# A change to a kernel

A Trainium2 kernel in Tile. Each change is traced through the code before it is run; then its result is given, and at the end why.

## The inputs

From the reference program:

~~~python
D_MODEL = 1024
BATCH = 1
SEQ = 256
DEPTH = 4
DEC_BATCH = 1
DEC_SEQ = 64
PAST_LEN = 256
CHUNK = 64
N_MIXERS = 3
N_RET = (DEPTH + 2) // 3
N_POOL = (DEPTH + 1) // 3
N_ATT = DEPTH // 3
D_FF = 2816
EPS = 1e-6
RET_HEADS = 4
RET_DK = D_MODEL // RET_HEADS
RET_DV = 2 * D_MODEL // RET_HEADS
ROPE_BASE = 10000.0
POOL_WINDOWS = (2, 4, 8, 16)
POOL_GROUPS = 4
POOL_GC = D_MODEL // POOL_GROUPS
POOL_BUF = 15
ATT_HEADS = 16
ATT_HD = D_MODEL // ATT_HEADS
LEFT_CHUNKS = 8
BAND_ROWS = LEFT_CHUNKS * CHUNK
REL_MIN = -(CHUNK - 1)
REL_MAX = 256
REL_SIZE = REL_MAX - REL_MIN + 1
NEG_INF = -1e30
kernel_name = 'hybrid_streaming_encoder_step'
F32 = jnp.float32
_drawn_inputs = setup_inputs
def setup_inputs(seed: int = 0) -> dict:
    key = jax.random.key(seed)
    ks = jax.random.split(key, 26)
    def nrm(k, shape, scale):
        return jax.random.normal(k, shape, F32) * scale
    wc = min(BAND_ROWS, PAST_LEN)
    d = D_MODEL
    return {
        'x_prompt': nrm(ks[0], (BATCH, SEQ, d), 1.0),
        'x_sample': nrm(ks[1], (DEC_BATCH, DEC_SEQ, d), 1.0),
        'c_prompt': nrm(ks[2], (BATCH, d), 1.0),
        'c_sample': nrm(ks[3], (DEC_BATCH, d), 1.0),
        'state_ret': nrm(ks[4], (N_RET, DEC_BATCH, RET_HEADS, RET_DK, RET_DV), 0.5),
        'state_pool': nrm(ks[5], (N_POOL, DEC_BATCH, POOL_BUF, d), 1.0),
        'cache_att_k': nrm(ks[6], (N_ATT, DEC_BATCH, wc, ATT_HEADS, ATT_HD), 1.0),
        'cache_att_v': nrm(ks[7], (N_ATT, DEC_BATCH, wc, ATT_HEADS, ATT_HD), 1.0),
        'norm_g': 1.0 + nrm(ks[8], (DEPTH, 3, d), 0.02),
        'ada_w': nrm(ks[9], (DEPTH, d, 9 * d), 0.5 * d ** -0.5),
        'ada_b': nrm(ks[10], (DEPTH, 9 * d), 0.02),
        'ffn1_w_in': nrm(ks[11], (DEPTH, d, 2 * D_FF), d ** -0.5),
        'ffn1_w_out': nrm(ks[12], (DEPTH, D_FF, d), D_FF ** -0.5),
        'ffn2_w_in': nrm(ks[13], (DEPTH, d, 2 * D_FF), d ** -0.5),
        'ffn2_w_out': nrm(ks[14], (DEPTH, D_FF, d), D_FF ** -0.5),
        'ret_w_in': nrm(ks[15], (N_RET, d, 6 * d), d ** -0.5),
        'ret_w_out': nrm(ks[16], (N_RET, 2 * d, d), (2 * d) ** -0.5),
        'ret_gn_g': 1.0 + nrm(ks[17], (N_RET, RET_HEADS, RET_DV), 0.02),
        'pool_w': nrm(ks[18], (N_POOL, POOL_GROUPS, POOL_GC, POOL_GC), POOL_GC ** -0.5),
        'pool_b': nrm(ks[19], (N_POOL, d), 0.02),
        'pool_scale': 1.0 + nrm(ks[20], (N_POOL, d), 0.02),
        'att_w_qkv': nrm(ks[21], (N_ATT, d, 3 * d), d ** -0.5),
        'att_w_o': nrm(ks[22], (N_ATT, d, d), d ** -0.5),
        'att_q_g': 1.0 + nrm(ks[23], (N_ATT, ATT_HD), 0.02),
        'att_k_g': 1.0 + nrm(ks[24], (N_ATT, ATT_HD), 0.02),
        'att_rel_bias': nrm(ks[25], (N_ATT, ATT_HEADS, REL_SIZE), 0.5),
    }
def setup_inputs(seed=0):
    import zlib
    import numpy as np
    out = dict(_drawn_inputs(seed))
    spreads = {}
    factors = {'cache_att_k': 2.8, 'ret_gn_g': 8.0, 'pool_b': 4.746, 'pool_scale': 8.0, 'att_q_g': 8.0}
    for name, (base, spread) in spreads.items():
        noise = np.random.default_rng([zlib.crc32(name.encode()), seed]).standard_normal(out[name].shape)
        drawn = base * np.exp(spread * noise) if base else spread * noise
        out[name] = __import__('jax').numpy.asarray(drawn.astype(out[name].dtype))
    for name, factor in factors.items():
        out[name] = (out[name] * factor).astype(out[name].dtype)
    return out
~~~

## The kernel

This version passes the check below. Parts that the changes do not touch are left out, as marked.

~~~python
import heapq
from collections import deque
from contextlib import ExitStack
import numpy as np
import concourse.bass as bass
import concourse.tile as tile
from concourse import mybir
from concourse._compat import with_exitstack
F32 = mybir.dt.float32
F32R = mybir.dt.float32r
I32 = mybir.dt.int32
AF = mybir.ActivationFunctionType
ALU = mybir.AluOpType
AX = mybir.AxisListType
PSUM = bass.MemoryType.PSUM
P = 128
D = 1024
KT = D // P
NP_, NS = 256, 64
NT = NP_ + NS
SEQS = ((0, NP_), (NP_, NT))
TOKT = ((0, 128), (128, 256), (256, 320))
NB = NT + 2
NPOOL = NB + 16
DEPTH = 4
DFF = 2816
FT = DFF // P
EPS = 1e-6
RH, RDK, RDV = 4, 256, 512
WINDOWS = (2, 4, 8, 16)
NBUF = 15
NPAIR = 8
HD = 64
REL_MIN, REL_MAX = -63, 256
NEG = -1e30
GAMMA = [1.0 - 2.0 ** (-5.0 - h) for h in range(RH)]
SUBS = []
for _i in range(DEPTH):
    SUBS += [("ffn1", _i), (("ret", "pool", "att")[_i % 3], _i), ("ffn2", _i)]
PE_STEP=1
ROOM_IN = {"ffn": 0.4, "ret": 0.1, "poo": 0.0, "att": 0.0}
# ... lines 42 to 47 stand in the diff
    out = []
    if kind in ("ffn1", "ffn2"):
        wi, wo = kind + "_w_in", kind + "_w_out"
        for m in range(FT):
            for kt in range(KT):
                out.append((wi, layer, kt, m * P))
                out.append((wi, layer, kt, DFF + m * P))
        for m in range(KT):
            for kt in range(FT):
                out.append((wo, layer, kt, m * P))
    elif kind == "ret":
        for h in range(RH):
            for base, n, w in ((0, 2, RDK), (D, 2, RDK), (2 * D, 4, RDV), (4 * D, 4, RDV)):
                for m in range(n):
                    for kt in range(KT):
                        out.append(("ret_w_in", j, kt, base + h * w + m * P))
        out += [("ret_w_out", j, kt, m * P) for m, kt in out_order(4 * RH, 12)]
    elif kind == "pool":
        for g in range(4):
            for kt in range(2):
                for m in range(2):
                    out.append(("pool_w", (j, g), kt, m * P))
    else:
        for hp, part in att_columns():
            for base in ((0, D), (2 * D,))[part]:
                for kt in range(KT):
                    out.append(("att_w_qkv", j, kt, base + hp * P))
        out += [("att_w_o", j, kt, m * P) for m, kt in out_order(NPAIR, 6)]
    return out
def out_order(nk, early):
    out = [(m, kt) for kts in (range(early), range(early, nk)) for m in range(4) for kt in kts]
# ... lines 79 to 86 stand in the diff
    starts, n = [], 0
    for kind, layer in subs:
        starts.append(n)
        n += len(sub_tiles(kind, layer)) // 8
    return starts, n
def ada_plan(subs):
    starts, total = chunk_starts(subs)
    due, room = {}, [0.0] * total
    for n, (kind, layer) in enumerate(subs):
# ... lines 96 to 108 left out
    for v in order:
        if got[due[v] - 2] >= done + KT:
            for t in range(KT):
                done += 1
                c = max(1, int(np.searchsorted(got, done - 1e-6)) - 1)
                plan.setdefault(c, []).append(("d", v, t))
        else:
            on_pe.append(v)
    at = 1.0
    for i, v in enumerate(on_pe):
        rest = min((due[u] - 2 - at) / (KT / PE_STEP * (k + 1)) for k, u in enumerate(on_pe[i:]))
        for kt in range(0, KT, PE_STEP):
            plan.setdefault(int(at), []).append(("a", v, kt))
            at += max(0.0, rest)
    return plan
def ada_layout(subs):
    return {v: what for todo in ada_plan(subs).values() for what, v, _ in todo} | {0: "a", 1: "a"}
class Consts:
    def __init__(self):
        self.at, self.parts, self.n = {}, [], 0
    def add(self, name, a):
        a = np.asarray(a, np.float32).reshape(P, -1)
        self.at[name] = (self.n, self.n + a.shape[1])
        self.parts.append(a)
        self.n += a.shape[1]
def constants():
    c = Consts()
    c.add("ident", np.eye(P))
# ... lines 137 to 139 left out
    c.add("blk", blk)
    c.add("ones", np.ones((P, 1)))
    own = (np.arange(P) >= NP_ - NPOOL + P) & (np.arange(P) < NT - NPOOL + P)
    c.add("own", own)
    c.add("rest", ~own)
    return c
def tables():
    c = Consts()
    half = RDK // 2
    inv = np.float32(10000.0) ** (-np.arange(half, dtype=np.float32) / np.float32(half))
    ang = np.arange(NT, dtype=np.float32)[None, :] * inv.astype(np.float32)[:, None]
    c.add("cos", np.cos(ang.astype(np.float64)))
    c.add("sin", np.sin(ang.astype(np.float64)))
# ... lines 153 to 156 left out
    c.add("dec", dec)
    kd = np.stack([g[:, :, 0] ** (255 - np.arange(P)[:, None]), g[:, :, 0] ** (127 - np.arange(P)[:, None]),
                   g[:, :, 0] ** np.maximum(63 - np.arange(P)[:, None], 0)], axis=2) / 16.0
    c.add("kdec", kd)
    c.add("qdec", np.broadcast_to(g ** (np.arange(NS) + 1.0)[None, None, :], (P, RH, NS)))
    return c
def windows():
    out = np.zeros((P, 4, 448))
    for g, w in enumerate(WINDOWS):
# ... lines 166 to 170 left out
        for i in range(NS):
            c = 384 + i
            for p in range(i - w + 1, i + 1):
                row = first + NP_ + p if p >= 0 else first + NB + NBUF + p
# ... lines 175 to 177 left out
CONSTS, TABLES = constants(), tables()
class Stream:
    def __init__(self, k, subs):
        self.k, self.nc = k, k.nc
        self.plan = ada_plan(subs)
        _, self.total = chunk_starts(subs)
# ... lines 184 to 186 left out
        for n in range(self.total):
            todo = self.plan.get(n, [])
            if n + AHEAD < self.total:
                self.units.append(("m", n + AHEAD))
# ... lines 191 to 196 left out
        for _ in range(NRAW):
            self.load()
    def load(self):
# ... lines 200 to 203 left out
        t = self.k.raw.tile([P, 1024], F32, tag="raw", name="raw")
        src = self.k.wmain[u[1]] if u[0] == "m" else self.k.wada[u[1], u[2]]
        self.nc.sync.dma_start(out=t, in_=src)
        self.loaded.append((u, t))
# ... lines 208 to 211 left out
    def split_hi(self, c):
        if c < self.total:
            t = self.take(("m", c))
            hi = self.k.split.tile([P, 1024], F32R, tag="hi", name="hi")
            self.nc.scalar.activation(out=hi, in_=t, func=AF.Copy)
            self.split_t[c] = [hi, t]
    def split_lo(self, c):
        if c < self.total:
            hi, t = self.split_t[c]
            lo = self.k.split.tile([P, 1024], F32R, tag="lo", name="lo")
            self.nc.vector.tensor_tensor(out=lo, in0=t, in1=hi.bitcast(F32), op=ALU.subtract)
            self.load()
            self.split_t[c][1] = lo
    def next_tile(self):
        return self.next_tiles(1)
    def next_tiles(self, n):
# ... lines 228 to 242 left out
        hi, lo = self.split_t[self.chunk]
        s = slice(self.pos * P, (self.pos + n) * P)
        self.pos += n
        return hi[:, s], lo[:, s]
class Kernel:
    def __init__(self, ctx, tc, a, subs):
        self.tc, self.nc, self.a = tc, tc.nc, a
        self.subs = subs
# ... lines 251 to 264 stand in the diff
            t = one.tile(shape, F32, tag=name, name=name)
            self.nc.sync.dma_start(out=t, in_=a[name])
            return t
        nc = self.nc
        self.ct = load("ct", [P, KT, 2])
        self.x = load("xt", [P, KT, NT])
# ... lines 271 to 275 left out
        def load_late():
            tab = load("tab", [P, TABLES.n])
            self.vecs = load("vecs", [P, 52])
            def const(name, *dims):
                lo, hi = TABLES.at[name]
                ap = tab[:, lo:hi]
# ... lines 282 to 284 left out
            self.qdec = const("qdec", RH, NS)
# ... lines 286 to 288 left out
        self.xh = one.tile([P, KT, NPOOL], F32R, tag="xh", name="xh")
        self.xl = one.tile([P, KT, NPOOL], F32R, tag="xl", name="xl")
        self.rx = one.tile([P, NPOOL], F32, tag="rx", name="rx")
        self.acc = one.tile([P, 384], F32, tag="acc", name="acc")
        self.cpad = one.tile([P, KT, 32], F32, tag="cpad", name="cpad")
        nc.vector.memset(self.rx, 1.0)
        nc.vector.memset(self.acc, 0.0)
        nc.vector.memset(self.cpad, 0.0)
        self.modv = {}
        self.ada_ps = None
    def mm3(self, out, hi, lo, xh, xl, start, stop):
        t = self.nc.tensor
# ... lines 301 to 319 stand in the diff
        v = self.nc.vector
        y = self.small.tile([P, n], F32, tag=f"y{n}", name="y")
        hm = self.small.tile([P, n], F32, tag=f"hm{n}", name="hm")
        t = self.small.tile([P, n], F32, tag=f"nt{n}", name="nt")
        v.tensor_scalar(out=y.bitcast(I32), in0=m.bitcast(I32), scalar1=-0.5, scalar2=1597463007.0,
                        op0=ALU.mult, op1=ALU.add)
        v.tensor_scalar(out=hm, in0=m, scalar1=-0.5, scalar2=None, op0=ALU.mult)
        for _ in range(3):
            v.tensor_tensor(out=t, in0=y, in1=hm, op=ALU.mult)
            v.tensor_tensor(out=t, in0=t, in1=y, op=ALU.mult)
            v.scalar_tensor_tensor(out=y, in0=t, scalar=1.5, in1=y, op0=ALU.add, op1=ALU.mult)
        return y
    def at(self, delay, f):
        self.queued += 1
        heapq.heappush(self.queue, (self.now + delay, self.queued, f))
    def after_norm(self, delay, f):
        self.at(max(delay, self.rx_at - self.now), f)
# ... lines 337 to 343 left out
    def ada_pe(self, v, kts):
        nc = self.nc
        for kt in kts:
# ... lines 347 to 353 left out
        if kts[-1] == KT - 1:
            tr = self.small.tile([P, KT, 32], F32, tag="adat", name="adat", bufs=1)
# ... lines 356 to 358 left out
    def ada_dve(self, v, i):
# ... lines 360 to 363 left out
        for s in range(2):
            nc.vector.scalar_tensor_tensor(out=self.junk, in0=t, scalar=1.0, in1=self.cb[:, s], op0=ALU.mult,
                                           op1=ALU.mult, accum_out=self.modv[v][:, i, s:s + 1])
# ... lines 367 to 369 left out
    def ada_end(self, v, o, src):
# ... lines 371 to 373 left out
        tt.tensor_tensor(out=o, in0=src, in1=self.ada_b[:, v].to_broadcast(dims), op=ALU.add)
        kind = self.subs[n][0]
        if what == 1:
            tt.scalar_tensor_tensor(out=o, in0=o, scalar=1.0, in1=self.norm_g[:, n].to_broadcast(dims),
                                    op0=ALU.add, op1=ALU.mult)
        elif what == 2 and kind in ("ffn1", "ffn2"):
            tt.tensor_scalar(out=o, in0=o, scalar1=0.5, scalar2=None, op0=ALU.mult)
        self.modv[v] = o
    def operand_hi(self, n, t):
        g = self.modv[3 * n + 1]
        for s, (b, e) in enumerate(SEQS):
            self.nc.scalar.activation(out=self.xh[:, t, b:e], in_=self.x[:, t, b:e], func=AF.Copy,
                                      scale=g[:, t, s:s + 1])
    def operand_lo(self, n, t):
        g = self.modv[3 * n + 1]
        for s, (b, e) in enumerate(SEQS):
            self.nc.vector.scalar_tensor_tensor(
# ... lines 391 to 397 stand in the diff
        if t:
            self.nc.vector.tensor_tensor(out=self.acc[:, 0:NT], in0=self.acc[:, 0:NT], in1=sq[:, 0:NT], op=ALU.add)
    def shift_columns(self, n):
        nc = self.nc
        b = self.modv[3 * n]
        nc.scalar.activation(out=self.xh[:, :, NT:NB], in_=b, func=AF.Copy)
        nc.vector.tensor_tensor(out=self.xl[:, :, NT:NB], in0=b, in1=self.xh[:, :, NT:NB].bitcast(F32), op=ALU.subtract)
    def rstd(self, cols):
        ps = self.wk.tile([P, 512], F32, tag="wk", name="stat")
        for k, (b, e) in enumerate(cols):
            self.nc.tensor.matmul(out=ps[:, k:k + 1], lhsT=self.acc[:, b:e], rhs=self.ones, start=True, stop=True)
        m = self.small.tile([P, 3], F32, tag="m3", name="m3")
        self.nc.vector.tensor_scalar(out=m, in0=ps[:, 0:3], scalar1=1.0 / D, scalar2=EPS, op0=ALU.mult, op1=ALU.add)
        return self.rsqrt(m, 3)
    def begin(self):
        nc = self.nc
        st = {}
        def stat():
            st["y"] = self.rstd(tuple((P * k, P * k + P) for k in range(3)))
        def spread():
            y = st["y"]
            ps = self.wk.tile([P, 512], F32, tag="wk", name="rps")
            for k, (b, e) in enumerate(TOKT):
                nc.tensor.matmul(out=ps[:, b:e], lhsT=y[:, k:k + 1].to_broadcast([P, P]), rhs=self.ident[:, 0:e - b],
                                 start=True, stop=True)
            nc.vector.tensor_copy(out=self.rx[:, 0:NT], in_=ps[:, 0:NT])
        self.at(5, stat)
        self.at(8, spread)
        self.rx_at = self.now + 8
    def residual(self, n, m, ps, gain=None):
        nc = self.nc
        self.finish_operand()
        g = self.modv[3 * n + 2] if gain is None else gain
        for s, (b, e) in enumerate(SEQS):
            nc.vector.scalar_tensor_tensor(out=self.x[:, m, b:e], in0=ps[:, b:e], scalar=g[:, m, s:s + 1],
                                           in1=self.x[:, m, b:e], op0=ALU.mult, op1=ALU.add)
        self.after_residual(n, m)
    def after_residual(self, n, m):
# ... lines 436 to 439 left out
        sq = self.square(m)
        def rest():
            self.operand_lo(n + 1, m)
            self.add_square(m, sq)
        self.unfinished = rest
        if m == KT - 1:
            self.finish_operand()
        else:
            self.at(1, self.finish_operand)
    def finish_operand(self):
        f, self.unfinished = self.unfinished, None
        if f is not None:
            f()
    def project(self, ps, ncol=NB):
# ... lines 454 to 491 stand in the diff
                    if n + 1 < len(self.subs):
                        self.shift_columns(n + 1)
# ... lines 494 to 500 stand in the diff
        with self.tc.tile_pool(name=f"ret{n}", bufs=2) as rp:
            y1 = [None] * (4 * RH)
            self.begin()
            for h in range(RH):
                self.retention_head(rp, j, h, y1)
            self.out_projection(n, 4 * RH, 12, y1)
    def retention_head(self, rp, j, h, y1):
        nc, a = self.nc, self.a
        q, k, v, g, o, on = [], [], [], [], [], []
# ... lines 510 to 526 stand in the diff
            v_(out=r0, in0=r0, in1=r1, op=ALU.subtract)
            v_(out=z0, in0=z0, in1=self.sin, op=ALU.mult)
            v_(out=z1, in0=z1, in1=self.cos, op=ALU.mult)
            v_(out=r1, in0=z0, in1=z1, op=ALU.add)
            z[:] = [r0, r1]
        def halves(t):
            return ((0, P, 0),) if t < 2 else ((0, NS, 0), (0, NS, NS))
        def k_rows(ts):
            ps = wk()
            for i, t in enumerate(ts):
# ... lines 537 to 540 left out
            for i, t in enumerate(ts):
                for b, e, o in halves(t):
                    nc.scalar.activation(out=kd[o:o + e, t, :], in_=ps[b:e, 256 * i:256 * i + 256], func=AF.Copy,
                                         scale=self.kdec[b:e, h, t:t + 1])
        def v_rows(t):
            b, e = TOKT[t]
            ps = wk()
            for i in range(4):
                nc.tensor.transpose(out=ps[0:e - b, P * i:P * i + P], in_=v[i][:, b:e], identity=self.ident)
            for b, e, o in halves(t):
                nc.scalar.activation(out=vt[o:o + e, t, :], in_=ps[b:e, :], func=AF.Copy)
        def scores():
            ps = wk()
            for out, kb, ke, qb, qe in ((ps[:, 0:256], 0, 128, 0, 256), (ps[:, 256:384], 128, 256, 128, 256),
                                        (ps[0:NS, 384:448], 256, 320, 256, 320)):
                for d in range(2):
                    nc.tensor.matmul(out=out, lhsT=k[d][:, kb:ke], rhs=q[d][:, qb:qe], start=d == 0, stop=d == 1)
            nc.vector.tensor_tensor(out=sd[:, 0:256], in0=ps[:, 0:256], in1=self.dec[:, h, :], op=ALU.mult)
            nc.vector.tensor_tensor(out=sd[:, 256:384], in0=ps[:, 256:384], in1=self.dec[:, h, 0:128], op=ALU.mult)
            nc.vector.tensor_tensor(out=sd[0:NS, 384:448], in0=ps[0:NS, 384:448], in1=self.dec[0:NS, h, 0:NS],
                                    op=ALU.mult)
            for d in range(2):
                nc.vector.tensor_tensor(out=qd[:, d], in0=q[d][:, NP_:NT], in1=self.qdec[:, h, :], op=ALU.mult)
        def attend(t):
# ... lines 565 to 567 left out
            ps = wk()
            pairs = (((sd[:, 0:128], vt[:, 0]),), ((sd[:, 128:256], vt[:, 0]), (sd[:, 256:384], vt[:, 1])),
                     ((qd[:, 0], s0[:, 0]), (qd[:, 1], s0[:, 1]), (sd[0:NS, 384:448], vt[0:NS, 2])))[t]
            for i, (w, x) in enumerate(pairs):
                nc.tensor.matmul(out=ps[0:r, :], lhsT=w, rhs=x, start=i == 0, stop=i == len(pairs) - 1)
            o.append(ps)
            st = self.small.tile([P, 6], F32, tag="bn", name="bn")
            nc.vector.bn_stats(out=st[0:r], in_=ps[0:r, :])
            nc.vector.bn_aggr(out=mv[0:r, t, :], in_=st[0:r])
        def group_norm():
            m = self.small.tile([P, 3], F32, tag="gnm", name="gnm")
            nc.vector.tensor_scalar(out=m, in0=mv[:, :, 1], scalar1=EPS, scalar2=None, op0=ALU.add)
            y = self.rsqrt(m, 3)
            nb = self.small.tile([P, 3], F32, tag="gnb", name="gnb")
            nc.vector.scalar_tensor_tensor(out=nb, in0=mv[:, :, 0], scalar=-1.0, in1=y, op0=ALU.mult, op1=ALU.mult)
            for t, (b, e) in enumerate(TOKT):
                r = e - b
                u = rp.tile([P, RDV], F32, tag="on", name="on", bufs=3)
                nc.scalar.activation(out=u[0:r], in_=o[t][0:r, :], func=AF.Identity, scale=y[0:r, t:t + 1],
                                     bias=nb[0:r, t:t + 1])
                on.append(u)
        def gate(i):
            ps = wk()
            for t, (b, e) in enumerate(TOKT):
# ... lines 592 to 598 stand in the diff
        def state_prompt(d):
# ... lines 600 to 606 stand in the diff
            ps = [wk(), wk()]
            for d in range(2):
# ... lines 609 to 621 stand in the diff
            nonlocal s0
            s0 = rp.tile([P, 2, RDV], F32, tag="s0", name="s0", bufs=1)
# ... lines 624 to 637 stand in the diff
        self.at(9, group_norm)
        last = h == RH - 1
        for i in range(4):
            self.at(13 + (1 if last else 2) * i, lambda i=i: gate(i))
# ... lines 642 to 649 stand in the diff
            hi, lo = self.stream.next_tile()
            if i == 0 and n + 1 < len(self.subs):
                self.shift_columns(n + 1)
# ... lines 653 to 661 stand in the diff
        nc, a = self.nc, self.a
        v = nc.vector
        cols = ((0, P), (P, 2 * P), (NPOOL - P, NPOOL))
        with self.tc.tile_pool(name=f"pool{n}", bufs=1) as pp:
            def one(name, shape):
                return pp.tile(shape, F32, tag=name, name=name)
            g, b = self.modv[3 * n + 1], self.modv[3 * n]
# ... lines 669 to 672 left out
            nc.scalar.activation(out=self.xh[:, :, NB:NPOOL], in_=buf, func=AF.Copy)
            v.tensor_tensor(out=self.xl[:, :, NB:NPOOL], in0=buf, in1=self.xh[:, :, NB:NPOOL].bitcast(F32),
                            op=ALU.subtract)
            gain, add = one("gain", [P, KT, 2]), one("add", [P, KT, 2])
            rows = one("rows", [P, KT, 2, NBUF])
            for s, (_, e) in enumerate(SEQS):
                v.tensor_tensor(out=gain[:, :, s], in0=self.modv[3 * n + 2][:, :, s], in1=self.vecs[:, 40:48],
                                op=ALU.mult)
                v.tensor_tensor(out=add[:, :, s], in0=gain[:, :, s], in1=self.vecs[:, 32:40], op=ALU.mult)
                nc.scalar.activation(out=rows[:, :, s], in_=self.x[:, :, e - NBUF:e], func=AF.Copy)
            u = [one(f"u{t}", [P, D]) for t in range(3)]
# ... lines 684 to 691 stand in the diff
                        c = 4 * q + 2 * i + kt
                        for t, (c0, c1) in enumerate(cols):
                            self.mm3(ps[t, q][:, 256 * i:256 * i + 256], self.xh[:, c, c0:c1], self.xl[:, c, c0:c1],
                                     hi, lo, kt == 0, kt == 1)
                if q == 0:
                    y = self.rstd(cols)
                    v.tensor_tensor(out=y[:, 2:3], in0=y[:, 2:3], in1=self.own, op=ALU.mult)
                    v.tensor_tensor(out=y[:, 2:3], in0=y[:, 2:3], in1=self.rest, op=ALU.add)
                    for m in range(KT):
                        for s, (c0, c1) in enumerate(SEQS):
                            nc.gpsimd.tensor_scalar(out=self.x[:, m, c0:c1], in0=self.x[:, m, c0:c1],
                                                    scalar1=add[:, m, s:s + 1], scalar2=None, op0=ALU.add)
            if n + 1 < len(self.subs):
                self.shift_columns(n + 1)
            for t in range(3):
                nc.scalar.activation(out=u[t][:, 0:512], in_=ps[t, 0], func=AF.Copy, scale=y[:, t:t + 1])
# ... lines 708 to 714 stand in the diff
                self.residual(n, m, po, gain)
            rp = self.wk.tile([P, 512], F32, tag="wk", name="rps")
            for t, (c0, c1) in enumerate(TOKT):
                o = c0 - cols[t][0]
                nc.tensor.matmul(out=rp[:, c0:c1], lhsT=y[:, t:t + 1].to_broadcast([P, P]),
                                 rhs=self.ident[:, o:o + c1 - c0], start=True, stop=True)
            full = [P, KT, NBUF]
            for s, (_, e) in enumerate(SEQS):
                r = rows[:, :, s]
                v.tensor_tensor(out=r, in0=r, in1=rp[:, None, e - NBUF:e].to_broadcast(full), op=ALU.mult)
                v.tensor_tensor(out=r, in0=r, in1=g[:, :, s:s + 1].to_broadcast(full), op=ALU.mult)
                v.tensor_tensor(out=r, in0=r, in1=b[:, :, s:s + 1].to_broadcast(full), op=ALU.add)
            nc.gpsimd.dma_start(out=a["pool_o"], in_=rows)
    def attention(self, n, layer):
        nc, a = self.nc, self.a
        with self.tc.tile_pool(name=f"att{n}", bufs=2) as ap:
            o1 = [None] * NPAIR
            self.begin()
            pairs = [self.attention_pair(ap, hp, o1) for hp in range(NPAIR)]
            for hp, part in att_columns():
                pairs[hp][part]()
            self.out_projection(n, NPAIR, 6, o1)
    def attention_pair(self, ap, hp, o1):
        nc, a = self.nc, self.a
        ts = nc.vector.tensor_scalar
        fb, fs, ck, cv, vt, pr, pt = (None,) * 7
        z = {}
        def start():
            nonlocal fb, fs, ck, cv, vt, pr, pt
            fb = ap.tile([P, 2, 384], F32, tag="fb", name="fb")
            nc.gpsimd.dma_start(out=fb, in_=a["fb"][:, hp])
            nc.gpsimd.memset(fb[0:64, :, 320:384], NEG)
            fs = ap.tile([P, NT], F32, tag="fs", name="fs")
# ... lines 748 to 769 stand in the diff
                for t, (b, e) in enumerate(TOKT):
                    c = 6 * i + 2 * t
                    for o in ((0,) if e - b == P else (0, 64)):
                        nc.tensor.matmul(out=ps[o:o + e - b, c:c + 2], lhsT=z[s][:, b:e], rhs=self.blk,
                                         start=True, stop=True)
            m = self.small.tile([P, 12], F32, tag="m12", name="m12")
            ts(out=m, in0=ps[:, 0:12], scalar1=1.0 / HD, scalar2=EPS, op0=ALU.mult, op1=ALU.add)
            y = z["y"] = self.rsqrt(m, 12)
            rq = z["rq"] = self.small.tile([P, 6], F32, tag="rq", name="rq")
            ts(out=rq, in0=y[:, 0:6], scalar1=HD ** -0.5, scalar2=None, op0=ALU.mult)
        def v_rows():
            ps = wk()
            for t, (b, e) in enumerate(TOKT):
                nc.tensor.transpose(out=ps[0:e - b, P * t:P * t + P], in_=z["v"][:, b:e], identity=self.ident)
            nc.scalar.activation(out=vt[:, 0:2].rearrange("p a b -> p (a b)"), in_=ps[:, 0:256], func=AF.Copy)
            nc.scalar.activation(out=vt[0:NS, 2], in_=ps[0:NS, 256:384], func=AF.Copy)
        def keys():
            ps = wk()
            for t, (b, e) in enumerate(TOKT):
                r = e - b
                w = z["y"][0:r, 6 + 2 * t:8 + 2 * t]
# ... lines 791 to 797 stand in the diff
            nc.gpsimd.dma_start(out=a["k_o"][hp], in_=kn)
            z["kq"] = kq
            ts(out=ck, in0=ck, scalar1=self.vecs[:, 48:49], scalar2=None, op0=ALU.mult)
        def softmax(parts):
            n = len(parts)
            nm = self.small.tile([P, n], F32, tag=f"nm{n}", name="nm")
            sm = self.small.tile([P, n], F32, tag=f"sm{n}", name="sm")
            for i, p in enumerate(parts):
                nc.vector.tensor_reduce(out=nm[:, i:i + 1], in_=p, axis=AX.X, op=ALU.max, negate=True)
                nc.scalar.activation(out=p, in_=p, func=AF.Exp, bias=nm[:, i:i + 1], accum_out=sm[:, i:i + 1])
            nc.vector.reciprocal(out=sm, in_=sm)
            for i, p in enumerate(parts):
                ts(out=p, in0=p, scalar1=sm[:, i:i + 1], scalar2=None, op0=ALU.mult)
        def scored(out, ps, rq, bias):
            nc.vector.scalar_tensor_tensor(out=out, in0=ps, scalar=rq, in1=bias, op0=ALU.mult, op1=ALU.add)
        def prompt_scores():
            q, k = z["q"], z["kq"]
            parts = []
            for e in range(2):
                ps = wk()
# ... lines 818 to 820 left out
                for t, (b, f) in enumerate(((0, 128), (128, 384))):
                    p = pr[:, 384 * e + b:384 * e + f]
                    scored(p, ps[:, b:f], z["rq"][:, 2 * t + e:2 * t + e + 1], fb[:, e, 384 - (f - b):384])
                    parts.append(p)
            softmax(parts)
        def sample_scores():
            ps = wk()
            q, k = z["q"], z["kq"]
# ... lines 829 to 832 left out
            p = pr[:, 768:1088]
# ... lines 834 to 837 left out
        def turn(e):
            ps = wk()
            src = [pr[:, c:min(c + P, 1088)] for c in range(384 * e, min(384 * e + 384, 1088), P)]
            for i, p in enumerate(src):
                r = p.shape[1]
                nc.tensor.transpose(out=ps[0:r, P * i:P * i + P], in_=p, identity=self.ident)
            if e < 2:
                nc.scalar.activation(out=pt[e], in_=ps[:, 0:384], func=AF.Copy)
            else:
                nc.scalar.activation(out=pt[e][:, 0:256], in_=ps[:, 0:256], func=AF.Copy)
                nc.scalar.activation(out=pt[e][0:NS, 256:384], in_=ps[0:NS, 256:384], func=AF.Copy)
        def values():
            ps = wk()
            for e in range(2):
                r = slice(64 * e, 64 * e + 64)
                s = pt[2].rearrange("p (t x) -> p t x", t=3)[:, :, 64 * e:64 * e + 64]
                for out, pairs in ((ps[r, 0:128], ((vt[:, 0, r], pt[e][:, 0:128]),)),
                                   (ps[r, 128:256], ((vt[:, 0, r], pt[e][:, 128:256]), (vt[:, 1, r], pt[e][:, 256:384]))),
                                   (ps[r, 256:320], ((cv[:, 0, r], s[:, 0]), (cv[:, 1, r], s[:, 1]),
                                                     (vt[0:NS, 2, r], s[0:NS, 2])))):
# ... lines 858 to 876 stand in the diff
    k = Kernel(ctx, tc, a, subs)
    nc = k.nc
    k.stream = Stream(k, subs)
    nc.scalar.activation(out=k.cpad[:, :, 0:2], in_=k.ct, func=AF.Silu)
    for t in range(KT):
        k.add_square(t, k.square(t))
# ... lines 883 to 896 left out
    nc.scalar.activation(out=k.cb, in_=k.cb, func=AF.Silu)
    for n, (kind, layer) in enumerate(subs):
# ... lines 899 to 907 left out
def kernel_body(ctx, tc, a, subs=SUBS):
    with tc.manual_schedule():
        build(ctx, tc, a, subs)
def feature_major(v, n):
    return np.ascontiguousarray(np.asarray(v).reshape(n, KT, P).transpose(2, 0, 1))
def lay_out(inputs, subs=SUBS):
    i = {k: np.asarray(v) for k, v in inputs.items()}
    f = np.float32
    tiles = [t for kind, layer in subs for t in sub_tiles(kind, layer)]
    wmain = np.empty((len(tiles) // 8, P, 8, P), f)
    for n, (w, j, kt, col) in enumerate(tiles):
# ... lines 919 to 934 left out
    fs = fb[0:NS, :, 0:NT].reshape(NS, NPAIR, 2, NT)
# ... lines 936 to 942 left out
    return {
# ... lines 944 to 952 left out
        "s0": i["state_ret"][:, 0].reshape(2, RH, 2, P, RDV).transpose(0, 1, 3, 2, 4),
        "win": windows(),
        "buf": np.concatenate([i["state_pool"][0, 0], np.zeros((1, D), f)]).reshape(16, KT, P).transpose(2, 1, 0),
        "ckt": i["cache_att_k"][0, 0].reshape(NP_, NPAIR, P).transpose(2, 1, 0),
        "cv": i["cache_att_v"][0, 0].reshape(2, P, D).transpose(1, 0, 2),
        "fb": fb.reshape(P, NPAIR, 2, 384),
        "fs": fs.transpose(2, 0, 1, 3).reshape(P, NPAIR, NT),
    }
OUTS = {
    "yt": (P, KT, NT),
    "ret_p": (2, RH, 2, P, RDV),
    "ret_s": (2, RH, 2, P, RDV),
    "pool_o": (P, KT, 2, NBUF),
    "k_o": (NPAIR, P, NT),
    "v_o": (NPAIR, P, NT),
}
def kernel(**inputs):
# ... lines 970 to 973 left out
    for name, v in lay_out(inputs).items():
        v = np.ascontiguousarray(v, dtype=np.float32)
        arrays[f"in_{name}"] = v
        a[name] = nc.dram_tensor(f"in_{name}", v.shape, F32, kind="ExternalInput").ap()
    for name, shape in OUTS.items():
        a[name] = nc.dram_tensor(f"out_{name}", shape, F32, kind="ExternalOutput").ap()
# ... lines 980 to 985 left out
    vo = got["v_o"].transpose(2, 0, 1).reshape(NT, 16, HD)
    pool = got["pool_o"].transpose(2, 3, 1, 0).reshape(2, NBUF, D)
    c = np.ascontiguousarray
    return (c(y[None, :NP_]), c(y[None, NP_:]),
            got["ret_p"].reshape(2, 1, RH, RDK, RDV), got["ret_s"].reshape(2, 1, RH, RDK, RDV),
            c(pool[None, 0:1]), c(pool[None, 1:2]),
            c(ko[None, None, :NP_]), c(vo[None, None, :NP_]), c(ko[None, None, NP_:]), c(vo[None, None, NP_:]))
~~~

## The check

Each version is built for the chip and then run in the instruction-level simulator with its race detector on. The run must end, and the outputs must be finite and agree with the reference within bounds. A version can fail by a data race, a semaphore race, a deadlock, NaN or inf, wrong values, a read of memory that it has not written, or a refusal by the build. The simulator fills memory that was never written with NaN and refuses most reads of bytes that still belong to an earlier tile. Tile gives a tile its slot at its first write; tiles of one tag take their slots in the order in which the code first writes them, while other ready work may be reordered; a deadlock over slots is found when the kernel is built.

## Change 1, to the kernel above

~~~diff
--- before.py
+++ after.py
@@ -42,6 +42,7 @@
 ROOM_OUT = {"ffn": 0.6, "ret": 0.4, "poo": 0.0, "att": 0.3}
 AHEAD = 3
 NRAW = 6
+NTWIN, NWIDE = 24, 2
 NSPLIT = AHEAD + 1
 def sub_tiles(kind, layer):
     j = layer // 3
@@ -79,8 +80,8 @@
     return out + [(m, kt) for m in range(4, KT) for kt in range(nk)]
 def att_columns():
     late = (NPAIR - 3, NPAIR - 2, NPAIR - 1)
-    out = []
-    for hp in range(NPAIR):
+    out = [(0, 0), (1, 0), (0, 1), (1, 1)]
+    for hp in range(2, NPAIR):
         out += [(hp, 0)] if hp in late else [(hp, 0), (hp, 1)]
     return out + [(hp, 1) for hp in late]
 def chunk_starts(subs):
@@ -251,14 +252,15 @@
         self.wmain, self.wada = a["wmain"], a["wada"]
         self.now, self.queued, self.queue = 0, 0, []
         self.rx_at = 0
-        self.unfinished = None
+        self.unfinished, self.half = None, None
         one = self.one = ctx.enter_context(tc.tile_pool(name="one", bufs=1))
         self.raw = ctx.enter_context(tc.tile_pool(name="raw", bufs=NRAW))
         self.split = ctx.enter_context(tc.tile_pool(name="split", bufs=NSPLIT))
         self.mod = ctx.enter_context(tc.tile_pool(name="mod", bufs=4))
         self.small = ctx.enter_context(tc.tile_pool(name="small", bufs=2))
-        self.wide = ctx.enter_context(tc.tile_pool(name="wide", bufs=48))
-        self.mm = ctx.enter_context(tc.tile_pool(name="mm", bufs=4, space=PSUM))
+        self.twin = ctx.enter_context(tc.tile_pool(name="twin", bufs=NTWIN))
+        self.wide = ctx.enter_context(tc.tile_pool(name="wide", bufs=NWIDE))
+        self.mm = ctx.enter_context(tc.tile_pool(name="mm", bufs=2, space=PSUM))
         self.wk = ctx.enter_context(tc.tile_pool(name="wk", bufs=3, space=PSUM))
         self.adap = ctx.enter_context(tc.tile_pool(name="adap", bufs=1, space=PSUM))
         def load(name, shape):
@@ -301,19 +303,32 @@
         t.matmul(out=out, lhsT=hi, rhs=xh, start=start, stop=False)
         t.matmul(out=out, lhsT=hi, rhs=xl, start=False, stop=False)
         t.matmul(out=out, lhsT=lo, rhs=xh, start=False, stop=stop)
-    def wide_t(self, name, dt=F32):
-        return self.wide.tile([P, NB], dt, tag="w", name=name)
+    def banks(self):
+        self.half = None
+        return self.mm.tile([P, 2, 512], F32, tag="mm", name="mm")
+    def bank(self):
+        if self.half is None:
+            t = self.banks()
+            self.half = t[:, 1]
+            return t[:, 0]
+        t, self.half = self.half, None
+        return t
+    def twins(self, name, dt=F32, n=2):
+        return self.twin.tile([P, n, NB], dt, tag="twin", name=name)
+    def single(self, name):
+        return self.wide.tile([P, NT], F32, tag="wide", name=name)
     def parts(self, src):
-        hi, lo = self.wide_t("ph", F32R), self.wide_t("pl", F32R)
-        self.nc.scalar.activation(out=hi[:, 0:NT], in_=src, func=AF.Copy)
-        self.nc.vector.tensor_tensor(out=lo[:, 0:NT], in0=src, in1=hi[:, 0:NT].bitcast(F32), op=ALU.subtract)
+        t = self.twins("part", F32R)
+        hi, lo = t[:, 0, 0:NT], t[:, 1, 0:NT]
+        self.nc.scalar.activation(out=hi, in_=src, func=AF.Copy)
+        self.nc.vector.tensor_tensor(out=lo, in0=src, in1=hi.bitcast(F32), op=ALU.subtract)
         return hi, lo
     def parts_later(self, src, done):
-        hi = self.wide_t("ph", F32R)
-        self.nc.scalar.activation(out=hi[:, 0:NT], in_=src, func=AF.Copy)
+        t = self.twins("part", F32R)
+        hi, lo = t[:, 0, 0:NT], t[:, 1, 0:NT]
+        self.nc.scalar.activation(out=hi, in_=src, func=AF.Copy)
         def rest():
-            lo = self.wide_t("pl", F32R)
-            self.nc.vector.tensor_tensor(out=lo[:, 0:NT], in0=src, in1=hi[:, 0:NT].bitcast(F32), op=ALU.subtract)
+            self.nc.vector.tensor_tensor(out=lo, in0=src, in1=hi.bitcast(F32), op=ALU.subtract)
             done((hi, lo))
         self.at(1, rest)
     def rsqrt(self, m, n):
@@ -391,7 +406,7 @@
                 out=self.xl[:, t, b:e], in0=self.x[:, t, b:e], scalar=g[:, t, s:s + 1],
                 in1=self.xh[:, t, b:e].bitcast(F32), op0=ALU.mult, op1=ALU.subtract)
     def square(self, t):
-        sq = self.acc if t == 0 else self.wide_t("sq")
+        sq = self.acc if t == 0 else self.single("sq")
         self.nc.scalar.activation(out=sq[:, 0:NT], in_=self.x[:, t, :], func=AF.Square)
         return sq
     def add_square(self, t, sq):
@@ -454,38 +469,37 @@
         for kt in range(KT):
             hi, lo = self.stream.next_tile()
             self.mm3(ps[:, 0:ncol], hi, lo, self.xh[:, kt, 0:ncol], self.xl[:, kt, 0:ncol], kt == 0, kt == KT - 1)
-    def normed(self, ps, name):
-        t = self.wide_t(name)
-        self.nc.vector.tensor_tensor(out=t, in0=ps[:, 0:NB], in1=self.rx[:, 0:NB], op=ALU.mult)
+    def normed(self, ps):
+        n = ps.shape[1]
+        t = self.twins("twin", n=n)
+        self.nc.vector.tensor_tensor(out=t, in0=ps[:, :, 0:NB],
+                                     in1=self.rx[:, None, 0:NB].to_broadcast([P, n, NB]), op=ALU.mult)
+        return [t[:, i] for i in range(n)]
+    def shifted(self, t, func=AF.Identity):
+        for s, (b, e) in enumerate(SEQS):
+            self.nc.scalar.activation(out=t[:, b:e], in_=t[:, b:e], func=func, bias=t[:, NT + s:NT + s + 1])
         return t
-    def shifted(self, t, func=AF.Identity, out=None):
-        out = t if out is None else out
-        for s, (b, e) in enumerate(SEQS):
-            self.nc.scalar.activation(out=out[:, b:e], in_=t[:, b:e], func=func, bias=t[:, NT + s:NT + s + 1])
-        return out
     def ffn(self, n):
         nc = self.nc
         hid = []
-        def evac(pg, pu):
-            tg, tu = self.normed(pg, "tg"), self.normed(pu, "tu")
-            self.shifted(tg, AF.Silu)
-            self.at(1, lambda: combine(tg, tu))
-        def combine(tg, tu):
-            for s, (b, e) in enumerate(SEQS):
-                nc.vector.scalar_tensor_tensor(out=tu[:, b:e], in0=tu[:, b:e], scalar=tu[:, NT + s:NT + s + 1],
-                                               in1=tg[:, b:e], op0=ALU.add, op1=ALU.mult)
-            self.parts_later(tu[:, 0:NT], hid.append)
+        def evac(ps):
+            g, u = self.normed(ps)
+            self.shifted(g, AF.Silu)
+            self.shifted(u)
+            self.at(1, lambda: combine(g[:, 0:NT], u[:, 0:NT]))
+        def combine(g, u):
+            nc.vector.tensor_tensor(out=u, in0=u, in1=g, op=ALU.mult)
+            self.parts_later(u, hid.append)
         self.begin()
         for m in range(FT):
-            pg = self.mm.tile([P, 512], F32, tag="mm", name="pg")
-            pu = self.mm.tile([P, 512], F32, tag="mm", name="pu")
+            ps = self.banks()
             for kt in range(KT):
-                for ps in (pg, pu):
+                for i in range(2):
                     hi, lo = self.stream.next_tile()
-                    self.mm3(ps[:, 0:NB], hi, lo, self.xh[:, kt, 0:NB], self.xl[:, kt, 0:NB], kt == 0, kt == KT - 1)
-            self.after_norm(1, lambda pg=pg, pu=pu: evac(pg, pu))
+                    self.mm3(ps[:, i, 0:NB], hi, lo, self.xh[:, kt, 0:NB], self.xl[:, kt, 0:NB], kt == 0, kt == KT - 1)
+            self.after_norm(1, lambda ps=ps: evac(ps))
         for m in range(KT):
-            po = self.mm.tile([P, 512], F32, tag="mm", name="po")
+            po = self.bank()
             for kt in range(FT):
                 hi, lo = self.stream.next_tile()
                 if m == 0 and kt == 0:
@@ -494,7 +508,7 @@
                 if kt >= len(hid):
                     self.flush()
                 h, l = hid[kt]
-                self.mm3(po[:, 0:NT], hi, lo, h[:, 0:NT], l[:, 0:NT], kt == 0, kt == FT - 1)
+                self.mm3(po[:, 0:NT], hi, lo, h, l, kt == 0, kt == FT - 1)
             self.residual(n, m, po)
     def retention(self, n, layer):
         nc, a, j = self.nc, self.a, layer // 3
@@ -510,17 +524,18 @@
         vt = rp.tile([P, 3, RDV], F32, tag="vt", name="vt", bufs=1)
         kd = rp.tile([P, 3, RDK], F32, tag="kd", name="kd", bufs=1)
         sd = rp.tile([P, 448], F32, tag="sd", name="sd", bufs=1)
-        qd = rp.tile([P, 2, NS], F32, tag="qd", name="qd")
+        qd = rp.tile([P, 2, NS], F32, tag="qd", name="qd", bufs=1)
         mv = self.small.tile([P, 3, 2], F32, tag="mv", name="mv")
         def wk():
             return self.wk.tile([P, 512], F32, tag="wk", name="wk")
         def linear(ps, dst):
-            dst.append(self.shifted(self.normed(ps, "lin")))
+            dst += [self.shifted(t) for t in self.normed(ps)]
         def gated(ps):
-            g.append(self.shifted(self.normed(ps, "gate"), AF.Silu))
+            g.extend(self.shifted(t, AF.Silu) for t in self.normed(ps))
         def rotate(z):
             z0, z1 = (t[:, 0:NT] for t in z)
-            r0, r1 = self.wide_t("r0")[:, 0:NT], self.wide_t("r1")[:, 0:NT]
+            r = self.twins("rot")
+            r0, r1 = r[:, 0, 0:NT], r[:, 1, 0:NT]
             v_ = nc.vector.tensor_tensor
             v_(out=r0, in0=z0, in1=self.cos, op=ALU.mult)
             v_(out=r1, in0=z1, in1=self.sin, op=ALU.mult)
@@ -592,7 +607,7 @@
                 nc.tensor.transpose(out=ps[:, b:e], in_=on[t][0:e - b, P * i:P * i + P],
                                     identity=self.ident[0:e - b, 0:e - b])
             c = 16 * j + 4 * h + i
-            y = self.wide_t("y")[:, 0:NT]
+            y = self.single("y")
             nc.vector.scalar_tensor_tensor(out=y, in0=ps[:, 0:NT], scalar=self.vecs[:, c:c + 1], in1=g[i][:, 0:NT],
                                            op0=ALU.mult, op1=ALU.mult)
             y1[4 * h + i] = self.parts(y)
@@ -600,7 +615,7 @@
             ps = wk()
             for t in range(2):
                 nc.tensor.matmul(out=ps, lhsT=kd[:, t, P * d:P * d + P], rhs=vt[:, t], start=t == 0, stop=t == 1)
-            st = rp.tile([P, RDV], F32, tag="st", name="st", bufs=4)
+            st = rp.tile([P, RDV], F32, tag="st", name="st", bufs=3)
             nc.scalar.activation(out=st, in_=ps, func=AF.Copy)
             nc.gpsimd.dma_start(out=a["ret_p"][j, h, d], in_=st)
         def state_sample():
@@ -609,13 +624,14 @@
                 r = slice(NS * d, NS * d + NS)
                 nc.tensor.matmul(out=ps[d], lhsT=kd[r, 2, P * d:P * d + P], rhs=vt[r, 2], start=True, stop=True)
             for d in range(2):
-                st = rp.tile([P, RDV], F32, tag="st", name="st", bufs=4)
+                st = rp.tile([P, RDV], F32, tag="st", name="st", bufs=3)
                 nc.vector.scalar_tensor_tensor(out=st, in0=s0[:, d], scalar=float(GAMMA[h] ** 64), in1=ps[d],
                                                op0=ALU.mult, op1=ALU.add)
                 nc.gpsimd.dma_start(out=a["ret_s"][j, h, d], in_=st)
-        def column(f):
-            ps = self.mm.tile([P, 512], F32, tag="mm", name="pr")
-            self.project(ps)
+        def columns(f):
+            ps = self.banks()
+            for i in range(2):
+                self.project(ps[:, i])
             self.after_norm(1, lambda: f(ps))
         s0 = None
         def load_state():
@@ -624,14 +640,13 @@
             nc.gpsimd.dma_start(out=s0, in_=a["s0"][j, h])
         self.at(12, load_state)
         for z in (q, k):
-            for _ in range(2):
-                column(lambda ps, z=z: linear(ps, z))
+            columns(lambda ps, z=z: linear(ps, z))
             self.after_norm(1, lambda z=z: rotate(z))
         self.at(7, lambda: k_rows((0, 1)))
         self.at(8, scores)
         self.at(9, lambda: k_rows((2,)))
-        for _ in range(4):
-            column(lambda ps: linear(ps, v))
+        for _ in range(2):
+            columns(lambda ps: linear(ps, v))
         for t in range(3):
             self.at(4 + t, lambda t=t: v_rows(t))
             self.at(7 + t, lambda t=t: attend(t))
@@ -642,8 +657,8 @@
         for d in range(2):
             self.at(18 + d if last else 14 + 2 * d, lambda d=d: state_prompt(d))
         self.at(20, state_sample)
-        for _ in range(4):
-            column(gated)
+        for _ in range(2):
+            columns(gated)
     def out_projection(self, n, nk, early, operands):
         ps = {}
         for i, (m, kt) in enumerate(out_order(nk, early)):
@@ -653,9 +668,9 @@
             if operands[kt] is None:
                 self.flush()
             if kt == 0:
-                ps[m] = self.mm.tile([P, 512], F32, tag="mm", name="po")
+                ps[m] = self.bank()
             h, l = operands[kt]
-            self.mm3(ps[m][:, 0:NT], hi, lo, h[:, 0:NT], l[:, 0:NT], kt == 0, kt == nk - 1)
+            self.mm3(ps[m][:, 0:NT], hi, lo, h, l, kt == 0, kt == nk - 1)
             if kt == nk - 1:
                 self.residual(n, m, ps[m])
     def pooling(self, n, layer):
@@ -684,8 +699,7 @@
             ps = {}
             for q in range(2):
                 for t in range(3):
-                    pool, tag = (self.wk, "wk") if q == 1 and t else (self.mm, "mm")
-                    ps[t, q] = pool.tile([P, 512], F32, tag=tag, name="pm")
+                    ps[t, q] = (self.wk.tile([P, 512], F32, tag="wk", name="pm") if q == 1 and t else self.bank())
                 for i in range(2):
                     for kt in range(2):
                         hi, lo = self.stream.next_tiles(2)
@@ -708,7 +722,7 @@
             for t in range(3):
                 v.tensor_scalar(out=u[t][:, 512:D], in0=ps[t, 1], scalar1=y[:, t:t + 1], scalar2=None, op0=ALU.mult)
             for m in range(KT):
-                po = self.mm.tile([P, 512], F32, tag="mm", name="po")
+                po = self.bank()
                 for t, (w0, w1, b0, b1) in enumerate(((0, 256, 0, 256), (256, 384, 128, 256), (384, 448, 256, 320))):
                     nc.tensor.matmul(out=po[:, b0:b1], lhsT=u[t][:, P * m:P * m + P], rhs=win[:, m // 2, w0:w1],
                                      start=t != 1, stop=t != 0)
@@ -748,22 +762,24 @@
             nc.gpsimd.dma_start(out=fs, in_=a["fs"][:, hp])
             ck = ap.tile([P, NP_], F32, tag="ck", name="ck")
             nc.gpsimd.dma_start(out=ck, in_=a["ckt"][:, hp])
-            cv = ap.tile([P, 2, P], F32, tag="cv", name="cv", bufs=3)
-            nc.gpsimd.dma_start(out=cv, in_=a["cv"][:, :, P * hp:P * hp + P])
             vt = ap.tile([P, 3, P], F32, tag="vt", name="vt")
             pr = ap.tile([P, 1088], F32, tag="pr", name="pr")
             pt = [ap.tile([P, 384], F32, tag=f"pt{e}", name="pt", bufs=1) for e in range(3)]
+        def old_values():
+            nonlocal cv
+            cv = ap.tile([P, 2, P], F32, tag="cv", name="cv")
+            nc.gpsimd.dma_start(out=cv, in_=a["cv"][:, :, P * hp:P * hp + P])
         def wk():
             return self.wk.tile([P, 512], F32, tag="wk", name="wk")
-        def linear(ps, name):
-            t = self.shifted(self.normed(ps, name))
-            z[name] = t[:, 0:NT]
-            if name == "v":
-                nc.gpsimd.dma_start(out=a["v_o"][hp], in_=t[:, 0:NT])
-            else:
-                sq = self.wide_t("sq")
-                nc.scalar.activation(out=sq[:, 0:NT], in_=t[:, 0:NT], func=AF.Square)
-                z[name + "2"] = sq
+        def linear(ps, names):
+            sq = self.twins("sq") if names == "qk" else None
+            for i, (t, name) in enumerate(zip(self.normed(ps), names)):
+                z[name] = self.shifted(t)[:, 0:NT]
+                if name == "v":
+                    nc.gpsimd.dma_start(out=a["v_o"][hp], in_=z[name])
+                else:
+                    z[name + "2"] = sq[:, i]
+                    nc.scalar.activation(out=z[name + "2"][:, 0:NT], in_=z[name], func=AF.Square)
         def stats():
             ps = wk()
             for i, s in enumerate(("q2", "k2")):
@@ -791,7 +807,8 @@
                 for i in range(2):
                     nc.tensor.matmul(out=ps[64 * i:64 * i + 64, b:e], lhsT=w[:, i:i + 1].to_broadcast([r, 64]),
                                      rhs=self.ident[0:r, 0:r], start=True, stop=True)
-            kn, kq = self.wide_t("kn")[:, 0:NT], self.wide_t("kq")[:, 0:NT]
+            t = self.twins("keys")
+            kn, kq = t[:, 0, 0:NT], t[:, 1, 0:NT]
             nc.vector.scalar_tensor_tensor(out=kn, in0=z["k"], scalar=self.vecs[:, 49:50], in1=ps[:, 0:NT],
                                            op0=ALU.mult, op1=ALU.mult)
             ts(out=kq, in0=kn, scalar1=self.vecs[:, 48:49], scalar2=None, op0=ALU.mult)
@@ -858,19 +875,19 @@
                     for i, (w, x) in enumerate(pairs):
                         nc.tensor.matmul(out=out, lhsT=w, rhs=x, start=i == 0, stop=i == len(pairs) - 1)
             o1[hp] = self.parts(ps[:, 0:NT])
-        def column(name):
-            ps = self.mm.tile([P, 512], F32, tag="mm", name="pr")
-            self.project(ps)
-            self.after_norm(1, lambda: linear(ps, name))
+        def columns(names):
+            ps = self.banks()[:, 0:len(names)]
+            for i in range(len(names)):
+                self.project(ps[:, i])
+            self.after_norm(1, lambda: linear(ps, names))
         def first():
             start()
-            column("q")
-            column("k")
-            for delay, f in ((4, stats), (7, keys), (9, prompt_scores), (10, sample_scores), (13, lambda: turn(0)),
+            columns("qk")
+            for delay, f in ((4, stats), (7, keys), (9, prompt_scores), (10, sample_scores), (11, old_values), (13, lambda: turn(0)),
                              (14, lambda: turn(1)), (15, lambda: turn(2)), (17, values)):
                 self.at(delay, f)
         def second():
-            column("v")
+            columns("v")
             self.at(5, v_rows)
         return first, second
 def build(ctx, tc, a, subs=SUBS):
~~~

### Trace

**Step 1, the hunks in order.**
- `NTWIN, NWIDE = 24, 2` are new constants.
- `att_columns` now opens (0,0),(1,0),(0,1),(1,1). `sub_tiles` and `attention` both consume it.
- Pools: `wide` of 48 becomes `twin` 24 plus `wide` 2, and `mm` goes from 4 to 2 slots.
- `banks`, `bank`, `twins` and `single` replace `wide_t`. `parts` and `parts_later` take one twin for hi and lo.
- `square` uses tag `wide`.
- `normed` handles n banks at once, and `shifted` works in place.
- `ffn` evacuates a bank pair and now shifts u on ScalarE.
- Retention: `qd` drops to 1 buffer, `st` to 3, and columns run in pairs. `gate` uses `single`.
- `out_projection` and pooling use `bank()`.
- Attention: `cv` moves to `old_values` at delay 11 with 2 slots. The q/k columns are paired, and `keys` takes a twin.

**Step 2, PSUM size and halves.** A `[P, 2, 512]` F32 tile is 4096 bytes per partition, which is two banks. Two slots make 4 banks, and with `wk` 3 and `adap` 1 the total is 8, PSUM's whole count. Each `mm3` output `ps[:, i, 0:NB]` has 322 columns inside one bank, so a `start` flag in half 0 cannot clear bits of half 1. Could a stale half leak out? `bank()` is called 8 times in the ffn output, 8 in `out_projection`, and 4+8 in pooling. All are even, and `banks()` resets `self.half`.

**Step 3, `mm` slots at the first norm.** `rx_at = self.now + 8` holds back evacuation. The lines of `next_tiles` that advance `now` are left out. In the old ffn four banks filled after 32 weight tiles, and the next matmul needed `pg` of m=0. New ffn: m=0 and m=1 fill both slots after the same 32 tiles, and m=2 needs the pair of m=0, whose `evac` is one queue entry at the same time as before. Retention: q is 16 tiles, k 16, and v is first to need a slot. Attention: qk0 16, qk1 16, then v0. Without the reorder v0 would have taken slot two after 16 tiles and qk1 would have stalled at tile 24; the new list prevents that. The blocked point stays at tile 32 in every case.

**Step 4, later `mm` trips.** ffn output: m=0,1 take one tile, m=2,3 the other. m=4 needs `residual` of 0 and 1, already emitted. `out_projection`: m=0..3 stay open in both tiles through the early part, and m=4 comes after residuals 0 to 3. The second gate pair is evacuated one unit into the projection, while m=2 starts 24 tiles in. Pooling: `ps[0,0]` and `ps[1,0]` share a tile, `ps[2,0]` and `ps[0,1]` the other. All are copied to `u` before the first `po`. No slot cycle appears.

**Step 5, stream order against columns.** For part 0, `sub_tiles` emits base 0 then D, eight kt each, and `columns("qk")` projects `ps[:, 0]` then `ps[:, 1]`. In ffn the `i` loop takes gate then up for each kt, matching the two appends. In retention q has n=2, k 2, v 4, g 4, projected in sequence. The weights match.

**Step 6, operands of `normed`.** in0 is PSUM `[P, n, 322]` with step 512, and in1 is SBUF with a zero-step middle dimension, so there is one PSUM input. The shapes agree, n=1 for v included. All 322 columns are written, so the bias at `NT + s` is written before `shifted` reads it. `shifted` writes only b:e, below NT, so the second sequence still finds its bias. In ffn the old form was (u + bias)·silu(g); the new one adds the bias first and multiplies after. The values are the same.

**Step 7, twin count.** Old ffn held 44 hi/lo tiles out of 48 while allocating 88, so slots are reused by release, not strictly in rotation. New: 22 `part` twins live at the end. At m=21 there are 21 parts plus its normed twin, then 22 plus one, 23 of 24; m=20's twin went after its `rest`, within four units. Retention at the last head: 12 finished operands, 2 rotated, 2 v and 2 g give 18, and later 16 operands plus 2. Attention: 8 outputs plus at most four twins for each of three pairs, 20. These fit.

**Step 8, `wide` with 2 slots.** Could two `sq` plus a `y` be alive? `residual` calls `finish_operand` first, so one `sq` waits at most. The last head's `gate` entries fall at 13 to 16 after v, that is 5 to 8 units into the projection, before the first residual near 12. `y` is consumed by `parts` at once. Closed.

**Step 9, `cv` with 2 slots, filled late.** `old_values` at 11 precedes `values` at 17, the printed reader. With X the end of qk5: qk6 ends at X+4 and qk7 at X+8. `cv` of pair 7 is written at X+19, and its slot belonged to pair 5, read by `values` at X+17. Pair 6 writes at X+15; pair 4's `values` is at X+11. The gpsimd queue is in order: `start(7)` at about X+4 waits for `fb` and `ck` of pair 5, read at X+9 and X+10. `cv` of pair 4, queued at X+5, sits behind it and is needed at X+11, after those reads. No loop. For pair 2, `start` at b+12 waits for reads at b+13 and b+14, and `cv` of pair 0 comes at b+15.

**Step 10, attention keys and v timing.** `stats` for pair 0 is queued after `linear`, with the same tile count as before. v0 ends at b+10, `v_rows` follows at b+15, and `values` comes at b+21. Pair 1: v ends at b+12, `v_rows` at b+17, `values` at b+25. `vt` is written before it is read.

**Step 11, SBUF space.** Old `wide` took 48·1312 = 62976 bytes (1288 padded to a multiple of 32). New twins take 24·2592 = 62208, plus `wide` 2·1280 = 2560. Retention gives back 512 + 2048 = 2560, from 30464 to 27904. Attention's pool falls from 30208 to 29184. The peak moves to attention: 62208 − 62976 + 2560 + 29184 − 30464 = 512 bytes above the old peak. The printed large tiles come to roughly 165 KB plus attention's 29 KB and the small tags, below the 208 KiB the Trainium skill's SBUF page gives. Several declarations (`cb`, `junk`, `mod` tags) are left out, so no exact total can be formed and this stays open as a risk.

**Step 12, weighing.** Slots, stream order, operands and values all close. The riskiest new access is the late `cv` write, closed by `(11, old_values)` ahead of `(17, values)` with pair 7 at X+19 after X+17. The only open risk is about 0.5 KB of peak space, which would appear as a build refusal. The forecast is a pass.

Verdict before the run: it passes the check (chance of passing: 77 in 100).

### Result

The version passed the check.

## Why change 1 passed

A near version deadlocked:

~~~text
DeadlockException: Deadlock detected!
Tile mm_16134 (needed by I-16143, InstMatmult from kernel.py::303) is waiting for a slot of tag 'mm' (without tag= or offset=, a tile's tag is its name) of pool 'mm' (bufs=2); all of that tag's slots are held by mm_16010, mm_16071.
Tile raw_16203 (needed by I-16204, InstDMACopy from kernel.py::207) is waiting for a slot of tag 'raw' (without tag= or offset=, a tile's tag is its name) of pool 'raw' (bufs=6); all of that tag's slots are held by raw_15910, raw_15972, raw_16027, raw_16057, raw_16108, raw_16141.
If the tiles on a line above must be live at the same time, raise bufs= for their tag or give some of them another tag.
[cut]
~~~

From that version to this one:

~~~diff
--- before.py
+++ after.py
@@ -81,6 +81,6 @@
 def att_columns():
     late = (NPAIR - 3, NPAIR - 2, NPAIR - 1)
-    out = []
-    for hp in range(NPAIR):
+    out = [(0, 0), (1, 0), (0, 1), (1, 1)]
+    for hp in range(2, NPAIR):
         out += [(hp, 0)] if hp in late else [(hp, 0), (hp, 1)]
     return out + [(hp, 1) for hp in late]
~~~

The place most easily broken is the opening of attention. `mm` now has two slots, and `banks()` gives each whole two-bank tile to `columns("qk")`, but also to `columns("v")`, which uses one half.

In the code, `begin` queues `spread` at 8 and sets `rx_at` to `now + 8`, so `after_norm` holds every `linear` until `self.rx` is rewritten. Until then no `mm` tile is freed.

The passing list `[(0, 0), (1, 0), (0, 1), (1, 1)]` fills the two slots with 16 + 16 = 32 weight tiles; the third tile is first written after that, when `spread` and `linear` are due. The near version begins (0,0), (0,1), (1,0): 16 + 8 = 24 weight tiles, then pair 1's q/k needs a third tile.

Its message fits: mm_16134, needed by an mm3 matmul, waits for a slot, and mm_16010 and mm_16071, likely qk0 and v0, hold both slots. Their release needs `spread`'s matmuls, traced later on the same TensorE. The starved raw_16203 is likely downstream.

The old kernel's four one-bank slots took q0, k0, v0, q1, also 32 tiles, which protected the old order.

The rule, that a tile waits until a slot of its tag is freed, is stated by the message.

On a chip. No chip run of this version is shown, and a pass in the simulator leaves that open.

The trace in hindsight. The forecast was right. Step 3 decided it: it named the stall "at tile 24" without the reorder, which the near run's message bears out, and the 32 tiles with it. 

Step 3 rests on the left-out lines of `next_tiles`, as it says. Steps 8 to 10 tacitly take one unit of `now` as four weight tiles, which is not printed; 24 tiles failing and 32 passing against `rx_at` fits it.

The pass settles step 11's open doubt: the 512 bytes of extra peak fit. It also settles for the build that 24 twins, two `wide` slots and two `cv` slots suffice.

To carry over. When one-bank PSUM tiles are merged into fewer, larger slots, count how much work fills all slots before the first delayed evacuation can run, and check whether a half-used tile in the visiting order shortens that span.
